# Rework of the opening phase (key and value projections, sum of squares of x, PSUM bank assignment, value staging) and of the staging layout at the start of the S5 phase

A Trainium2 kernel in raw Bass, reviewed for correctness before it was run.

## The reference

~~~python
import math
import jax, jax.numpy as jnp
from jax import lax
import numpy as np
D_MODEL = 1024
BATCH = 1
SEQ = 1024
DEPTH = 1
DEC_BATCH = 1
DEC_SEQ = 512
PAST_LEN = 128
D_S5 = D_MODEL // 2
S5_GROUP = 16
S5_GROUPS = D_S5 // S5_GROUP
S5_STATE = 64
N_DIR = 2
D_CONV = D_MODEL // 2
CONV_WIDTH = 3
N_MEM = 256
XATTN_HEADS = 4
XATTN_HEAD_DIM = D_MODEL // XATTN_HEADS
D_FF = -(-8 * D_MODEL // (3 * 256)) * 256
N_GATES = 2
D_IN = D_S5 + 3 * D_CONV + N_GATES * D_MODEL
EPS = 1e-6
DT_MIN = 1e-3
DT_MAX = 1e-1
kernel_name = "hybrid_s5_shortconv_memxattn_encoder"
def rmsnorm(x, g):
    xf = x.astype(jnp.float32)
    r = lax.rsqrt(jnp.mean(xf * xf, axis=-1, keepdims=True) + EPS)
    return (xf * r * g.astype(jnp.float32)).astype(x.dtype)
def s5_combine(e1, e2):
    a1, b1 = e1
    a2, b2 = e2
    return a1 * a2, a2 * b1 + b2
def s5_direction(u, a_re, a_im, log_dt, b_re, b_im, c_re, c_im, reverse):
    f32 = jnp.float32
    A = lax.complex(a_re.astype(f32), a_im.astype(f32))
    dt = jnp.exp(log_dt.astype(f32))[:, None]
    A_bar = jnp.exp(A * dt)
    Bm = lax.complex(b_re.astype(f32), b_im.astype(f32))
    B_bar = ((A_bar - 1.0) / A)[..., None] * Bm
    Cm = lax.complex(c_re.astype(f32), c_im.astype(f32))
    bu = jnp.einsum("gnp,blgp->blgn", B_bar, u.astype(jnp.complex64))
    a = jnp.broadcast_to(A_bar, bu.shape)
    _, h = lax.associative_scan(s5_combine, (a, bu), reverse=reverse, axis=1)
    return jnp.einsum("gpn,blgn->blgp", Cm, h).real
def hybrid_mixer(xn, w_in, b_gate, s5_a_re, s5_a_im, s5_log_dt, s5_b_re, s5_b_im,
                 s5_c_re, s5_c_im, s5_d, w_glu_a, w_glu_b, conv_w, w_conv_out, w_o):
    f32 = jnp.float32
    bsz, L, _ = xn.shape
    proj = jnp.einsum("bld,de->ble", xn, w_in)
    u_s5, x_c, gate_b, gate_c, g = jnp.split(
        proj, [D_S5, D_S5 + D_CONV, D_S5 + 2 * D_CONV, D_S5 + 3 * D_CONV], axis=-1)
    gates = jax.nn.sigmoid((g + b_gate).astype(f32))
    u = u_s5.astype(f32).reshape(bsz, L, S5_GROUPS, S5_GROUP)
    y = (s5_direction(u, s5_a_re[0], s5_a_im[0], s5_log_dt[0], s5_b_re[0], s5_b_im[0],
                      s5_c_re[0], s5_c_im[0], reverse=False)
         + s5_direction(u, s5_a_re[1], s5_a_im[1], s5_log_dt[1], s5_b_re[1], s5_b_im[1],
                        s5_c_re[1], s5_c_im[1], reverse=True))
    y = y.reshape(bsz, L, D_S5) + s5_d.astype(f32) * u_s5.astype(f32)
    y = jax.nn.gelu(y).astype(xn.dtype)
    s5_out = (y @ w_glu_a) * jax.nn.sigmoid(y @ w_glu_b)
    z = gate_c * x_c
    zp = jnp.pad(z, ((0, 0), (1, 1), (0, 0)))
    zc = conv_w[0] * zp[:, :-2] + conv_w[1] * zp[:, 1:-1] + conv_w[2] * zp[:, 2:]
    conv_out = (gate_b * zc) @ w_conv_out
    merged = gates[..., :D_MODEL] * s5_out.astype(f32) + gates[..., D_MODEL:] * conv_out.astype(f32)
    return merged.astype(xn.dtype) @ w_o
def memory_cross_attention(hn, mem, norm_mem_g, w_q, w_kv, w_xo):
    bsz, L, _ = hn.shape
    mn = rmsnorm(mem, norm_mem_g)
    q = (hn @ w_q).reshape(bsz, L, XATTN_HEADS, XATTN_HEAD_DIM)
    k, v = jnp.split(mn @ w_kv, 2, axis=-1)
    k = k.reshape(bsz, N_MEM, XATTN_HEADS, XATTN_HEAD_DIM)
    v = v.reshape(bsz, N_MEM, XATTN_HEADS, XATTN_HEAD_DIM)
    s = jnp.einsum("blhd,bmhd->bhlm", q, k).astype(jnp.float32) * (XATTN_HEAD_DIM ** -0.5)
    p = jax.nn.softmax(s, axis=-1).astype(v.dtype)
    o = jnp.einsum("bhlm,bmhd->blhd", p, v).reshape(bsz, L, D_MODEL)
    return o @ w_xo
def swiglu(hn, w_gate_up, w_down):
    gate, up = jnp.split(hn @ w_gate_up, 2, axis=-1)
    return (jax.nn.silu(gate) * up) @ w_down
def trunk(x, mem, norm_mix_g, w_in, b_gate, s5_a_re, s5_a_im, s5_log_dt, s5_b_re, s5_b_im,
          s5_c_re, s5_c_im, s5_d, w_glu_a, w_glu_b, conv_w, w_conv_out, w_o,
          norm_xattn_g, norm_mem_g, w_q, w_kv, w_xo, norm_ffn_g, w_gate_up, w_down,
          norm_final_g):
    h = x
    for l in range(DEPTH):
        xn = rmsnorm(h, norm_mix_g[l])
        h = h + hybrid_mixer(xn, w_in[l], b_gate[l], s5_a_re[l], s5_a_im[l], s5_log_dt[l],
                             s5_b_re[l], s5_b_im[l], s5_c_re[l], s5_c_im[l], s5_d[l],
                             w_glu_a[l], w_glu_b[l], conv_w[l], w_conv_out[l], w_o[l])
        hn = rmsnorm(h, norm_xattn_g[l])
        h = h + memory_cross_attention(hn, mem, norm_mem_g[l], w_q[l], w_kv[l], w_xo[l])
        hn = rmsnorm(h, norm_ffn_g[l])
        h = h + swiglu(hn, w_gate_up[l], w_down[l])
    return rmsnorm(h, norm_final_g)
def setup_inputs(seed: int = 0) -> dict:
    key = jax.random.key(seed)
    ks = jax.random.split(key, 32)
    f32 = jnp.float32
    nrm = lambda k, shape, scale: jax.random.normal(k, shape, f32) * scale
    gain = lambda k, shape: 1.0 + 0.02 * jax.random.normal(k, shape, f32)
    sd = (DEPTH, N_DIR, S5_GROUPS, S5_STATE)
    n_idx = jnp.arange(S5_STATE, dtype=f32)
    return {
        "x_prompt": nrm(ks[0], (BATCH, SEQ, D_MODEL), 1.0),
        "x_sample": nrm(ks[1], (DEC_BATCH, DEC_SEQ, D_MODEL), 1.0),
        "mem_prompt": nrm(ks[2], (BATCH, N_MEM, D_MODEL), 1.0),
        "mem_sample": nrm(ks[3], (DEC_BATCH, N_MEM, D_MODEL), 1.0),
        "norm_mix_g": gain(ks[4], (DEPTH, D_MODEL)),
        "w_in": nrm(ks[5], (DEPTH, D_MODEL, D_IN), D_MODEL ** -0.5),
        "b_gate": nrm(ks[6], (DEPTH, N_GATES * D_MODEL), 0.01),
        "s5_a_re": -0.5 + 0.01 * jax.random.normal(ks[7], sd, f32),
        "s5_a_im": math.pi * n_idx + 0.01 * jax.random.normal(ks[8], sd, f32),
        "s5_log_dt": jax.random.uniform(ks[9], (DEPTH, N_DIR, S5_GROUPS), f32,
                                        math.log(DT_MIN), math.log(DT_MAX)),
        "s5_b_re": nrm(ks[10], sd + (S5_GROUP,), (2 * S5_GROUP) ** -0.5),
        "s5_b_im": nrm(ks[11], sd + (S5_GROUP,), (2 * S5_GROUP) ** -0.5),
        "s5_c_re": nrm(ks[12], (DEPTH, N_DIR, S5_GROUPS, S5_GROUP, S5_STATE), (2 * S5_STATE) ** -0.5),
        "s5_c_im": nrm(ks[13], (DEPTH, N_DIR, S5_GROUPS, S5_GROUP, S5_STATE), (2 * S5_STATE) ** -0.5),
        "s5_d": nrm(ks[14], (DEPTH, D_S5), 1.0),
        "w_glu_a": nrm(ks[15], (DEPTH, D_S5, D_MODEL), D_S5 ** -0.5),
        "w_glu_b": nrm(ks[16], (DEPTH, D_S5, D_MODEL), D_S5 ** -0.5),
        "conv_w": nrm(ks[17], (DEPTH, CONV_WIDTH, D_CONV), CONV_WIDTH ** -0.5),
        "w_conv_out": nrm(ks[18], (DEPTH, D_CONV, D_MODEL), D_CONV ** -0.5),
        "w_o": nrm(ks[19], (DEPTH, D_MODEL, D_MODEL), D_MODEL ** -0.5),
        "norm_xattn_g": gain(ks[20], (DEPTH, D_MODEL)),
        "norm_mem_g": gain(ks[21], (DEPTH, D_MODEL)),
        "w_q": nrm(ks[22], (DEPTH, D_MODEL, D_MODEL), D_MODEL ** -0.5),
        "w_kv": nrm(ks[23], (DEPTH, D_MODEL, 2 * D_MODEL), D_MODEL ** -0.5),
        "w_xo": nrm(ks[24], (DEPTH, D_MODEL, D_MODEL), D_MODEL ** -0.5),
        "norm_ffn_g": gain(ks[25], (DEPTH, D_MODEL)),
        "w_gate_up": nrm(ks[26], (DEPTH, D_MODEL, 2 * D_FF), D_MODEL ** -0.5),
        "w_down": nrm(ks[27], (DEPTH, D_FF, D_MODEL), D_FF ** -0.5),
        "norm_final_g": gain(ks[28], (D_MODEL,)),
    }
def reference(x_prompt, x_sample, mem_prompt, mem_sample, norm_mix_g, w_in, b_gate,
              s5_a_re, s5_a_im, s5_log_dt, s5_b_re, s5_b_im, s5_c_re, s5_c_im, s5_d,
              w_glu_a, w_glu_b, conv_w, w_conv_out, w_o, norm_xattn_g, norm_mem_g,
              w_q, w_kv, w_xo, norm_ffn_g, w_gate_up, w_down, norm_final_g):
    weights = (norm_mix_g, w_in, b_gate, s5_a_re, s5_a_im, s5_log_dt, s5_b_re, s5_b_im,
               s5_c_re, s5_c_im, s5_d, w_glu_a, w_glu_b, conv_w, w_conv_out, w_o,
               norm_xattn_g, norm_mem_g, w_q, w_kv, w_xo, norm_ffn_g, w_gate_up, w_down,
               norm_final_g)
    y_prompt = trunk(x_prompt, mem_prompt, *weights)
    y_sample = trunk(x_sample, mem_sample, *weights)
    return (y_prompt, y_sample)
_drawn_inputs = setup_inputs
def setup_inputs(seed=0):
    import zlib
    import numpy as np
    out = dict(_drawn_inputs(seed))
    spreads = {}
    factors = {'norm_mix_g': 3.078,
     'b_gate': 8.0,
     's5_a_re': 64.0,
     's5_a_im': 28.424,
     's5_log_dt': 28.944,
     's5_b_re': 39.84,
     's5_b_im': 39.76,
     's5_c_re': 39.848,
     's5_c_im': 39.696,
     'norm_xattn_g': 8.0,
     'norm_mem_g': 8.0,
     'norm_ffn_g': 15.174,
     'norm_final_g': 7.449}
    for name, (base, spread) in spreads.items():
        noise = np.random.default_rng([zlib.crc32(name.encode()), seed]).standard_normal(out[name].shape)
        drawn = base * np.exp(spread * noise) if base else spread * noise
        out[name] = __import__('jax').numpy.asarray(drawn.astype(out[name].dtype))
    for name, factor in factors.items():
        out[name] = (out[name] * factor).astype(out[name].dtype)
    return out
~~~

## The kernel before

This version passed the check below.

Parts that the change does not touch are left out, as marked.

~~~python
import math
import concourse.bass as bass
from concourse import mybir
F32 = mybir.dt.float32
F32R = mybir.dt.float32r
I32 = mybir.dt.int32
ALU = mybir.AluOpType
ACT = mybir.ActivationFunctionType
AX = mybir.AxisListType
P = 128
D = 1024
KT = D // P
T_PROMPT, T_SAMPLE = 1024, 512
T = T_PROMPT + T_SAMPLE
BLK = 512
NB = T // BLK
NMEM = 256
M2 = 2 * NMEM
HEADS, HD = 4, 256
DH = 512
HT = DH // P
DFF = 2816
FT = DFF // P
EPS = 1e-6
SCALE = HD ** -0.5
GROUPS, GP, NS = 32, 16, 64
GD = 2 * GROUPS
C = 8
NC = T // C
NCP, NCS = T_PROMPT // C, T_SAMPLE // C
SLOTS = NC + 2
SLOT_S = NCP + 1
LAGS = 2 * C - 1
NPOW = C + 1
SLOTW = 1024
RING = 6
STAGES = [("kv", 16, 1), ("u", 4, 3), ("conv", 12, 3), ("co", 4, 6), ("gate", 16, 3), ("glu", 8, 6),
# ... lines 38 to 45 left out
CHUNKS = FT // 2
CH_SLOTS, CH_RES = 6, 4 * NB + 2 * 4 * NB
NSLOT = _n + CHUNKS * CH_SLOTS
LOG2E = 1.4426950408889634
LN2_HI, LN2_LO = 0.693359375, -2.12194440e-4
POOL_TILES = 2
QUAD = 4
WROW = 20 * GP
SCAN_STEPS = NCP
ROUND = 12582912.0
TWO_PI = (6.28125, 0.0019350051879882812, 3.0199159819185e-07)
# ... lines 57 to 70 left out
def build(nc, io, scratch):
# ... lines 72 to 78 left out
    FSQ = nc.alloc_sbuf_tensor_at("FSQ", [P, KT, T], F32, offset=base)
    XN = keep("XN", [2, KT, T], F32R)
    WR = keep("WR", [2, SLOTW])
    WHI = keep("WHI", [2, SLOTW], F32R)
    WLO = keep("WLO", [2, SLOTW], F32R)
    RB = keep("RB", [T])
# ... lines 85 to 93 left out
    LR = keep("LR", [GD])
    LI = keep("LI", [GD])
# ... lines 96 to 101 left out
    K = 1024
    def at(name, kb, shape, dt=F32):
        assert w0 + kb * K + 4 * math.prod(shape) <= nc.sbuf_usable_end, name
        return nc.alloc_sbuf_tensor_at(name, [P] + shape, dt, offset=w0 + int(kb * K))
    MN = at("MN", 0, [2, KT, M2], F32R)
    MEM = at("MEM", 32, [KT, M2])
    XS = at("XS", 48, [2, T])
    SQ = at("SQ", 60, [2, T])
    ACC = at("ACC", 72, [T])
    MACC = at("MACC", 78, [M2])
    MSQ = at("MSQ", 80, [2, M2])
    KVS = at("KVS", 32, [2, M2])
    RM = at("RM", 84, [M2])
    NT0 = at("NT0", 86, [BLK])
    PA = at("PA", 88, [16, GD])
    BX, BY, CX, CY, BBX, BBY = (at(n, 36 + 2 * i, [GROUPS, GP]) for i, n in
                                enumerate(("BX", "BY", "CX", "CY", "BBX", "BBY")))
    PVR, PVI, PWR, PWI = (at(n, 64.5 + 2.25 * i, [NPOW, GD]) for i, n in
                          enumerate(("PVR", "PVI", "PWR", "PWI")))
    PR, PI = at("PR", 76, [NPOW, GD]), at("PI", 78.25, [NPOW, GD])
    TB = at("TB", 76, [2, 4 * NPOW * GP])
    TC = at("TC", 80.5, [2, 4 * NPOW * GP])
    TX = at("TX", 85, [4 * NPOW * GP])
    UB = at("UB", 48, [2, C, NC])
    CIN = at("CIN", 0, [HT, 2, T], F32R)
    XC = at("XC", 48, [T + 1])
    Z = at("Z", 54.25, [T + 3])
    TT = at("TT", 60.5, [2, BLK])
    COS = at("COS", 72.5, [2, T])
    H = at("H", 0, [SLOTS, GD])
    U = at("U", 48.5, [GROUPS, NC])
    VT = at("VT", 72.5, [2, 4 * P])
    LL = at("LL", 76.5, [2, 2, LAGS * GP])
    DM = at("DM", 80.5, [GROUPS, GP])
    VN = at("VN", 84.5, [2, 4, P])
    WK = at("WK", 88.5, [2, 4, P])
    BBL = at("BBL", 92.5, [2, 4, GP])
    S1, S2 = at("S1", 91, [2, GD]), at("S2", 92, [2, GD])
    TG = at("TG", 72.5, [2, BLK])
    GS = at("GS", 76.5, [T])
    WO = [at(f"WO{n}", kb, [QUAD, 2, P]) for n, kb in enumerate((82.5, 72.5))]
    ML = [at(f"ML{n}", kb, [QUAD, P]) for n, kb in enumerate((86.5, 76.5))]
    YHL = at("YHL", 0, [2, HT, T], F32R)
    YL = at("YL", 48.5, [HT, C, NC])
    G1L, G2L, COL = at("G1L", 48, [2, T]), at("G2L", 60, [2, T]), at("COL", 72, [2, T])
    SB = at("SB", 84, [T])
    HR = at("HR", 0, [KT, T])
    SQ2 = at("SQ2", 48, [2, T])
    ACC2 = at("ACC2", 82, [T])
    NT = at("NT", 88, [BLK])
    QS = at("QS", 66, [2, T])
    XR = at("XR", 66, [2, T])
    KL = at("KL", 48, [2, 2, M2])
    VL = at("VL", 56, [2, 2, 4, P])
    PB = at("PB", 64, [2, 4, NMEM])
    PT = at("PT", 72, [2, 2, BLK])
    QL = at("QL", 80, [2, 2, BLK])
    AF = at("AF", 48, [2, 2, T], F32R)
    SG = at("SG", 72, [T])
    TF = at("TF", 78, [2, BLK])
    U_d, CO_d, G_d, V_d, W_d, BB_d, L_d, M_d, Y_d, KV_d, Q_d = (
        scratch[k] for k in ("U", "CO", "G", "V", "W", "BB", "L", "M", "Y", "KV", "Q"))
    K_d = KV_d[0:KT]
    VV_d = KV_d[KT:2 * KT].rearrange("e p (m d) -> e p m d", d=P)
    VBANKS = [(2, 3, 4, 5), (0, 1, 6, 7)]
    PS = [nc.alloc_psum_tensor(f"bank{i}", [P, BLK], F32) for i in range(8)]
    sem = {}
    def S(name):
        if name not in sem:
            sem[name] = nc.alloc_semaphore(name)
        return sem[name]
    raw = [S("raw_even"), S("raw_odd")]
    whi, wlo = S("weights_hi"), S("weights_lo")
    res, evac = S("results"), S("evacuated")
    def loop(eng, times):
        return eng.Fori(0, times)
    block = nc.Block()
    block.__enter__()
    def zcols(b):
        return slice(b * BLK + (b == 2), (b + 1) * BLK + (b == 2))
    def blk(b):
        return slice(b * BLK, (b + 1) * BLK)
    def bank(q):
        return PS[(q - RES0["u"]) % RING]
    def sums_bank(norm, b):
        return PS[0] if norm == 3 and b == 2 else PS[6 + b % 2]
    def one(a, i):
        return a[:, i] if isinstance(i, int) else a[:, bass.ds(i, 1)].rearrange(
            {3: "p o a -> p (o a)", 4: "p o a b -> p (o a) b"}[len(a.shape)])
    def tile_of(a, i):
        return a[i] if isinstance(i, int) else a[bass.ds(i, 1)].rearrange("o p t -> p (o t)")
    @block.sync
    def _(sp):
        def weights(n, parity, i=0):
            if not (isinstance(i, int) and n + 2 * i < 2):
                sp.wait_ge(wlo, n - 1 + 2 * i)
            sp.dma_start(WR[:, parity, :], tile_of(io["W_all"], n + 2 * i)).then_inc(raw[parity], 16)
# ... lines 199 to 211 left out
        def keys(i, more_x):
            for par in range(2):
                n = 2 * i + par
                weights(SLOT0["kv"] + par + 2, par, i)
                if more_x:
                    sp.wait_ge(S("x_lo"), n + 1)
                    sp.wait_ge(S("x_acc"), n + 1)
                    sp.dma_start(XS[:, par, :], tile_of(io["xT"], n + 2)).then_inc(S(f"x_in{par}"), 16)
                sp.wait_ge(evac, n + 1)
                sp.dma_start(tile_of(KV_d, n), KVS[:, par, :]).then_inc(S(f"kv_stored{par}"), 16)
        with loop(nc.sync, 3) as i:
            keys(i, True)
        keys(3, False)
        def store_values(half):
            for m in range(M2 // P):
                n = KT + 4 * half + m
                sp.wait_ge(evac, n + 1)
                sp.dma_start(VV_d[4 * half:4 * half + 4, :, m, :].rearrange("e p d -> p e d"),
                             KVS[:, n % 2, :].rearrange("p (e d) -> p e d", d=P)).then_inc(S(f"kv_stored{n % 2}"), 16)
        for j in range(8):
            weights(SLOT0["kv"] + KT + j + 2, j % 2)
            if j == 4:
                store_values(0)
        store_values(1)
        for j in range(4):
            weights(SLOT0["u"] + j + 2, j % 2)
            sp.wait_ge(evac, RES0["u"] + NB * (j + 1))
            sp.dma_start(U_d[j * P:(j + 1) * P], UB[:, j % 2]).then_inc(S(f"u_stored{j % 2}"), 16)
        with loop(nc.sync, 6) as i:
            for par in range(2):
                weights(SLOT0["conv"] + par + 2, par, i)
        u_rows = U_d.rearrange("(g p) s c -> p s g c", p=GP)
        for j in range(4):
# ... lines 245 to 252 left out
            for e in range(2):
                sp.wait_ge(evac, RES0["co"] + 6 * j + 3 * (e + 1))
                sp.dma_start(CO_d[2 * j + e], COS[:, e, :]).then_inc(S(f"co_stored{e}"), 16)
        for par in range(2):
            sp.wait_ge(S(f"tables_stored{par}"), 2 * 4 * 32)
# ... lines 258 to 353 left out
        for par in range(2):
            sp.wait_ge(S(f"kv_stored{par}"), 128)
            sp.wait_ge(S(f"q_stored{par}"), 16)
        for n in range(2):
            load_memory(n)
        sp.wait_ge(S("rms"), 2 * NB)
        for n in range(2):
            load_queries(n)
# ... lines 362 to 378 left out
        for b in range(NB):
            for k in range(0, KT, 2):
                if k >= POOL_TILES:
                    sp.wait_ge(S("y_out"), (KT - POOL_TILES) * b + k + 2 - POOL_TILES)
                else:
                    sp.wait_ge(S("y_out_pool"), POOL_TILES * (b + 1))
                sp.dma_start(io["yT"][k:k + 2, :, blk(b)].rearrange("k p t -> p k t"), HR[:, k:k + 2, blk(b)]
                             ).then_inc(S("out_stored"), 16)
        sp.wait_ge(S("out_stored"), 16 * NB * KT // 2)
    @block.gpsimd
    def _(pool):
        step = Count(S("pool_step"))
        def then(ins):
            step.up(ins)
            pool.wait_ge(step.sem, step.n)
        def tt(out, a, b, op):
            then(nc.gpsimd.tensor_tensor(out, a, b, op))
        pool.wait_ge(S("consts_in"), 7 * 16)
        pool.wait_ge(S("params_made"), 1)
        pool.wait_ge(S("rms"), NB)
        AR, AI, CR, CI, CIS = (PA[:, j, :] for j in (3, 4, 5, 6, 7))
        T1, T2 = TX[:, 0:GD], TX[:, GD:2 * GD]
        plus, minus = sgn[:, 0:1], sgn[:, 1:2]
        step.up(nc.gpsimd.memset(PR[:, 0, :], 1.0))
        then(nc.gpsimd.memset(PI[:, 0, :], 0.0))
        for k in range(1, NPOW):
            tt(T1, PR[:, k - 1, :], AR, ALU.mult)
            tt(T2, PI[:, k - 1, :], AI, ALU.mult)
            tt(PR[:, k, :], T1, T2, ALU.subtract)
            tt(T1, PR[:, k - 1, :], AI, ALU.mult)
# ... lines 409 to 419 left out
        for d in range(2):
            if d:
                pool.wait_ge(S("bb_stored"), 16)
            for dst, src in ((BX, "BX"), (BY, "BY"), (CX, "CX"), (CY, "CY")):
                pool.dma_start(dst[:], io[src][d]).then_inc(S("bc_in"), 16)
            pool.wait_ge(S("bc_in"), 64 * (d + 1))
            cr, ci = (a[:, d * GROUPS:(d + 1) * GROUPS].unsqueeze(2).to_broadcast([P, GROUPS, GP])
                      for a in (CR, CIS))
# ... lines 428 to 433 left out
            tt(BBY[:], BBY[:], bt, ALU.subtract)
            pool.dma_start(BB_d[d], BBX[:]).then_inc(S("bb_stored"), 16)
            with loop(nc.gpsimd, 4) as i:
                step.enter(i, 8)
                for par in range(2):
# ... lines 439 to 447 left out
                    v, w = cut(TB[:, par, :], C), cut(TC[:, par, :], NPOW)
                    pool.wait_ge(S(f"tables_stored{par}"), 32 * (4 * d + i))
                    tt(v, values(BBX, C), powers(PVR, C), ALU.mult)
                    tt(cut(TX, C), values(BBY, C), powers(PVI, C), ALU.mult)
                    nc.gpsimd.tensor_tensor(v, v, cut(TX, C), ALU.add).then_inc(S("tables_made"), 1)
                    pool.wait_ge(S("tables_made"), made + 1)
                    pool.dma_start(V_d[:, bass.ds(g0, 4), d, :],
                                   TB[:, par, 0:4 * P].rearrange("p (g c) -> p g c", g=4)
                                   ).then_inc(S(f"tables_stored{par}"), 16)
                    tt(w, values(CX, NPOW), powers(PWR, NPOW), ALU.mult)
                    tt(cut(TX, NPOW), values(CY, NPOW), powers(PWI, NPOW), ALU.mult)
                    nc.gpsimd.tensor_tensor(w, w, cut(TX, NPOW), ALU.add).then_inc(S("tables_made"), 1)
                    pool.wait_ge(S("tables_made"), made + 2)
                    pool.dma_start(W_d[:, bass.ds(g0, 4), NPOW * GP * d:NPOW * GP * (d + 1)],
                                   TC[:, par, :].rearrange("p (g c) -> p g c", g=4)
                                   ).then_inc(S(f"tables_stored{par}"), 16)
                step.leave(4)
        with loop(nc.gpsimd, 4) as i:
            for b in range(2):
                pool.wait_ge(S(f"glu_in{b}"), 48 * (i + 1))
                nc.gpsimd.tensor_tensor(G2L[:, b, :], G2L[:, b, :], COL[:, b, :], ALU.mult
                                        ).then_inc(S("gated_conv"), 1)
        pool.wait_ge(S("gained"), POOL_TILES)
        for b in range(NB):
            pool.wait_ge(S("rms"), NB * 3 + b + 1)
            for k in range(POOL_TILES):
                h = HR[:, k, blk(b)]
                nc.gpsimd.tensor_tensor(h, h, RB[:, blk(b)], ALU.mult).then_inc(S("y_out_pool"), 1)
    @block.tensor
    def _(pe):
        def product(out, w, x, first, last):
            pe_mm = nc.tensor.matmul
            pe_mm(out, w[1], x[0], start=first, stop=False)
            pe_mm(out, w[0], x[1], start=False, stop=False)
            return pe_mm(out, w[0], x[0], start=False, stop=last)
        def wts(par, c):
            return WHI[:, par, c * P:(c + 1) * P], WLO[:, par, c * P:(c + 1) * P]
        def xin(k, b):
            return XN[:, 0, k, blk(b)], XN[:, 1, k, blk(b)]
        def dense(q, i, each, par, tiles, ins):
            for r, (cols, b) in enumerate((t, b) for t in tiles for b in range(NB)):
                pe.wait_ge(evac, q + r - RING + 1 + each * i)
                for k, c in enumerate(cols):
                    last = product(bank(q + r)[:], wts(par, c), ins(k, b), k == 0, k == len(cols) - 1)
                last.then_inc(res, 1)
        def last_pair(name, norm):
# ... lines 494 to 498 left out
            for k in range(KT):
                for b in range(NB):
                    if k == 0:
                        pe.wait_ge(evac, q + b - RING + 1)
                    last = product(bank(q + b)[:], wts(1, k), xin(k, b), k == 0, k == KT - 1)
                    if k == KT - 1:
                        last.then_inc(res, 1)
                if k < KT - 1:
                    last.then_inc(S("xn_free"), 1)
        def slots(name, times, tiles, ins, first=0):
            per = NB * len(tiles)
            with nc.tensor.Fori(first, times) as i:
                for par in range(2):
                    pe.wait_ge(wlo, SLOT0[name] + par + 1 + 2 * i)
                    dense(RES0[name] + per * par, i, 2 * per, par, tiles, ins)
        K8 = [list(range(KT))]
        K4 = [list(range(HT)), list(range(HT, 2 * HT))]
        def first_pair(name, ready, norm=None):
            q = RES0[name]
            pe.wait_ge(wlo, SLOT0[name] + 1)
            pe.wait_ge(evac, q + NB - RING)
            for k in range(KT):
                pe.wait_ge(*ready(k))
                for b in range(NB):
                    last = product(bank(q + b)[:], wts(0, k), xin(k, b), k == 0, k == KT - 1)
                    if k == KT - 1:
                        last.then_inc(res, 1)
            if norm is not None:
                sums(norm, ACC2, range(2))
            pe.wait_ge(wlo, SLOT0[name] + 2)
            q += NB
            for b in range(NB):
                pe.wait_ge(evac, q + b - RING + 1)
                for k in range(KT):
                    last = product(bank(q + b)[:], wts(1, k), xin(k, b), k == 0, k == KT - 1)
                last.then_inc(res, 1)
                if norm is not None and b == 0:
                    sums(norm, ACC2, range(2, NB))
        def first_half_pair(name, ready, ins):
# ... lines 538 to 548 left out
        def sums(norm, acc, blocks=range(NB)):
            if norm:
                pe.wait_ge(S("squares_added"), KT * norm)
            else:
                pe.wait_ge(S("x_acc"), KT)
            for b in blocks:
                if b == 2 and norm < 3:
                    pe.wait_ge(S("rms"), NB * norm + 1)
                nc.tensor.matmul(sums_bank(norm, b)[:], ones[:], acc[:, blk(b)], start=True, stop=True
                                 ).then_inc(S("sums"), 1)
        def key(i, par):
            n = 2 * i + par
            pe.wait_ge(wlo, n + 1)
            if not isinstance(i, int) or i:
                pe.wait_ge(evac, n - 1)
            for k in range(KT):
                if n == 0 if isinstance(i, int) else False:
                    pe.wait_ge(S("mem_lo"), k + 1)
                last = product(PS[par][:], wts(par, k), (MN[:, 0, k, :], MN[:, 1, k, :]), k == 0, k == KT - 1)
            last.then_inc(res, 1)
        def value(half, j):
            par = j % 2
            pe.wait_ge(wlo, KT + 4 * half + j + 1)
            for m in range(M2 // P):
                rows = slice(m * P, (m + 1) * P)
                for kk in range(2):
                    k, cols = 2 * j + kk, slice(kk * BLK, (kk + 1) * BLK)
                    last = product(PS[VBANKS[half][m]][:], (MN[:, 0, k, rows], MN[:, 1, k, rows]),
                                   (WHI[:, par, cols], WLO[:, par, cols]), k == 0, k == KT - 1)
            last.then_inc(res, 1)
        key(0, 0)
        pe.wait_ge(S("consts_in"), 7 * 16)
        pe.wait_ge(S("mem_acc"), KT)
        nc.tensor.matmul(PS[6][:], ones[:], MACC[:], start=True, stop=True).then_inc(S("mem_sums"), 1)
        for m in range(M2 // P):
            last = nc.tensor.matmul(PS[7][:, m:m + 1], MACC[:, m * P:(m + 1) * P], ones[:, 0:1],
                                    start=True, stop=True)
        last.then_inc(S("mem_sums"), 1)
        key(0, 1)
        with nc.tensor.Fori(1, 4) as i:
            key(i, 0)
            key(i, 1)
        pe.wait_ge(S("mem_rms"), 2)
        sums(0, ACC)
        for half in range(2):
            if half:
                pe.wait_ge(evac, KT)
                pe.wait_ge(S("rms"), NB)
            for j in range(4):
                value(half, j)
        pe.wait_ge(evac, RES0["u"])
        first_pair("u", lambda k: (S("x_lo"), k + 1))
        slots("u", 2, K8, xin, first=1)
        slots("conv", 6, K8, xin)
        cin = lambda k, b: (CIN[:, k, 0, blk(b)], CIN[:, k, 1, blk(b)])
        first_half_pair("co", lambda k: (S("cin_lo"), NB * (k + 1)), cin)
        slots("co", 2, K4, cin, first=1)
        pe.wait_ge(evac, RES0["gate"])
        pe.wait_ge(S("u_in"), 128)
        def s5a(i):
            for par in range(2):
                it = 2 * i + par
                pe.wait_ge(S(f"s5a_in{par}"), 48 * (i + 1))
                for j in range(4):
                    last = nc.tensor.transpose(PS[par][:, j * P:(j + 1) * P], VN[:, par, j, :], ident[:])
                last.then_inc(S("v_turned"), 1)
                if not isinstance(i, int):
# ... lines 616 to 725 left out
        def down(c, part, each_q):
# ... lines 727 to 729 left out
            for e0 in (0, 2):
                for k in range(2):
                    for r, (e, b) in enumerate((e, b) for e in (e0, e0 + 1) for b in range(NB)):
                        n = q + 3 * e0 + r
                        if k == 0:
                            pe.wait_ge(evac, n - RING + 1 + CH_RES * c)
                        pe.wait_ge(S("act_lo"), NB * k + b + 1 + 2 * NB * c)
                        last = product(bank(n)[:], wts(par, 2 * e + k), (AF[:, 0, k, blk(b)], AF[:, 1, k, blk(b)]),
# ... lines 738 to 754 left out
    def _(act):
# ... lines 756 to 764 left out
        def root(out, in_):
            return nc.scalar.activation(out, in_, ACT.Abs_reciprocal_sqrt, scale=1.0 / D, bias=epsc[:, 0:1])
        def roots(norm):
            for b in range(NB):
                act.wait_ge(S("sums"), NB * norm + b + 1)
# ... lines 770 to 773 left out
        for k in range(KT):
            if k % 2 == 0:
                act.wait_ge(S(f"mem_in{k // 2}"), 16)
            copy(MN[:, 0, k, :], MEM[:, k, :], gains[:, 1, k:k + 1]).then_inc(S("mem_hi"), 1)
            if k >= 2:
                act.wait_ge(S("mem_acc"), k - 1)
            nc.scalar.activation(MSQ[:, k % 2, :], MEM[:, k, :], ACT.Square).then_inc(S("mem_sq"), 1)
        def x_tile(i, par):
            n = 2 * i + par
            act.wait_ge(S(f"x_in{par}"), 16 * (i + 1))
            apart()
            copy(one(XN[:, 0], n), XS[:, par, :], gains[:, 0, bass.ds(n, 1)]).then_inc(S("x_hi"), 1)
            if not isinstance(i, int):
                act.wait_ge(S("x_acc"), n - 1)
            nc.scalar.activation(SQ[:, par, :], XS[:, par, :], ACT.Square).then_inc(S("x_sq"), 1)
        act.wait_ge(raw[1], 16)
        copy(WHI[:, 1, :], WR[:, 1, :]).then_inc(whi, 1)
        act.wait_ge(S("consts_in"), 7 * 16)
        act.wait_ge(S("mem_sums"), 1)
        root(RM[:], PS[6][:]).then_inc(S("mem_root"), 1)
        act.wait_ge(S("mem_sums"), 2)
        root(rcol[:], PS[7][:, 0:4]).then_inc(S("mem_root"), 1)
        x_tile(0, 0)
        hi(2, 1)
        x_tile(0, 1)
        with nc.scalar.Fori(1, 4) as i:
            hi(1, 0, i, 2)
            x_tile(i, 0)
            hi(2, 1, i, 2)
            x_tile(i, 1)
        roots(0)
        for j in range(8):
            hi(KT + j + 1, KT + j)
            if j == 4:
                act.wait_ge(S("angles"), 2)
                nc.scalar.activation(PA[:, 9, :], PA[:, 9, :], ACT.Sin).then_inc(S("sines"), 1)
                nc.scalar.activation(PA[:, 10, :], PA[:, 10, :], ACT.Sin).then_inc(S("sines"), 1)
        def hi_pair(name, i, each, par):
            hi(SLOT0[name] + par + 1, RES0[name] + each * par, i, 2 * each)
        for j in range(4):
            hi(SLOT0["u"] + j + 1, RES0["u"] + NB * j)
        with loop(nc.scalar, 2) as i:
            for par in range(2):
                act.wait_ge(S(f"kv_stored{par}"), 128 * i)
            for jj in range(2):
                j = 2 * i + jj
# ... lines 820 to 838 left out
        def states_away(it, src, d, signal):
            dst = H[:, :, bass.ds(d * GROUPS + 2 * it, 2)].rearrange("p s g -> p g s")
            src = src[:, 0:2 * NC].rearrange("p (g c) -> p g c", g=2)
            for lo, n, c in ((1, NCP, 0), (SLOT_S + 1, NCS, NCP)):
                copy(dst[:, :, lo:lo + n], src[:, :, c:c + n]).then_inc(signal, 1)
        def s5a(i):
            for par in range(2):
                it = 2 * i + par
                act.wait_ge(S("v_turned"), it + 1)
                if not isinstance(i, int):
                    act.wait_ge(S("states_bwd"), it - 1)
                copy(VT[:, par, :], PS[par][:]).then_inc(S("v_staged"), 1)
                act.wait_ge(S("states_fwd"), it + 1)
                apart()
                states_away(it, PS[2 + par], 0, S("h_fwd"))
        for e in range(2):
            act.wait_ge(S(f"co_stored{e}"), 64)
        s5a(0)
        with nc.scalar.Fori(1, 8) as i:
            s5a(i)
        def gate(i):
            for par in range(2):
                hi_pair("gate", i, NB, par)
                act.wait_ge(S("gate_stored"), 32 * i + 16 * par)
                copy(bcol[:, par:par + 1], bgate[:, bass.ds(2 * i + par, 1)]).then_inc(S("bias"), 1)
                act.wait_ge(S("bias"), 2 * i + par + 1)
                for b in range(NB):
                    n = NB * par + b
                    act.wait_ge(evac, RES0["gate"] + n + 1 + 2 * NB * i)
# ... lines 868 to 987 left out
    def _(dve):
        step = Count(S("vector_step"))
        def then(ins):
            step.up(ins)
            dve.wait_ge(step.sem, step.n)
        V = nc.vector
        def tt(out, a, b, op):
            then(V.tensor_tensor(out, a, b, op))
        def ts(out, a, s1, s2, op0, op1=None):
            then(V.tensor_scalar(out, a, s1, s2, op0, op1) if op1 is not None
                 else V.tensor_scalar(out, a, s1, None, op0))
        def lo(m, di_i=0):
            par = m % 2
            dve.wait_ge(whi, m + 1 + di_i)
# ... lines 1002 to 1005 left out
        def newton(r, total, scratch):
# ... lines 1007 to 1010 left out
            return V.tensor_tensor(r, r, t, ALU.mult)
        def reciprocals(norm):
            for b in range(NB):
                dve.wait_ge(S("root"), NB * norm + b + 1)
                newton(RB[:, blk(b)], sums_bank(norm, b)[:], NT if norm else NT0).then_inc(S("rms"), 1)
                dve.wait_ge(S("rms"), NB * norm + b + 1)
        A_RE, A_IM, DT, AR, AI, CR, CI, CIS, E, X9, X10, X11, X12, X13, X14, X15 = (PA[:, j, :] for j in range(16))
        def exp_range(x):
# ... lines 1019 to 1033 left out
        def parameters(part):
# ... lines 1035 to 1039 left out
            elif part == 2:
# ... lines 1041 to 1046 left out
                ts(AI, AI, 3.1415925, -3.1415925, ALU.min, ALU.max)
                V.tensor_scalar(X9, AI, 1.0, None, ALU.mult).then_inc(S("angles"), 1)
                V.tensor_scalar(X10, AI, 0.5, None, ALU.mult).then_inc(S("angles"), 1)
            elif part == 3:
                exp_range(AR)
            elif part == 4:
                exp_series(E)
            elif part == 5:
# ... lines 1055 to 1058 left out
                tt(AI, E, X9, ALU.mult)
                ts(X11, AR, -1.0, None, ALU.add)
                tt(X12, A_RE, A_RE, ALU.mult)
                tt(X13, A_IM, A_IM, ALU.mult)
                tt(X12, X12, X13, ALU.add)
                then(V.reciprocal(X12, X12))
            elif part == 6:
                tt(X13, X11, A_RE, ALU.mult)
                tt(X14, AI, A_IM, ALU.mult)
                tt(X13, X13, X14, ALU.add)
                tt(CR, X13, X12, ALU.mult)
                tt(X13, AI, A_RE, ALU.mult)
                tt(X14, X11, A_IM, ALU.mult)
                tt(X13, X13, X14, ALU.subtract)
                V.tensor_tensor(CI, X13, X12, ALU.mult).then_inc(S("params_made"), 1)
        V.memset(MACC[:], 0.0).then_inc(S("cleared"), 1)
        V.memset(ACC[:], 0.0).then_inc(S("cleared"), 1)
        dve.wait_ge(S("cleared"), 2)
        lo(0)
        dve.wait_ge(S("gains_in"), 16)
        for k in range(KT):
            dve.wait_ge(S("mem_hi"), k + 1)
            V.scalar_tensor_tensor(out=MN[:, 1, k, :], in0=MEM[:, k, :], scalar=gains[:, 1, k:k + 1],
                                   in1=MN[:, 0, k, :].bitcast(F32), op0=ALU.mult, op1=ALU.subtract
                                   ).then_inc(S("mem_lo"), 1)
            if k:
                dve.wait_ge(S("mem_acc"), k)
            dve.wait_ge(S("mem_sq"), k + 1)
            V.tensor_tensor(MACC[:], MACC[:], MSQ[:, k % 2, :], ALU.add).then_inc(S("mem_acc"), 1)
        lo(1)
        def kv(i, par):
            n = 2 * i + par
            dve.wait_ge(res, n + 1)
            dve.wait_ge(S(f"kv_stored{par}"), 16 * i)
            V.tensor_tensor(KVS[:, par, :], PS[par][:], RM[:], ALU.mult).then_inc(evac, 1)
        def x_tile(i, par):
            n = 2 * i + par
            dve.wait_ge(S("x_hi"), n + 1)
            V.scalar_tensor_tensor(out=one(XN[:, 1], n), in0=XS[:, par, :], scalar=gains[:, 0, bass.ds(n, 1)],
                                   in1=one(XN[:, 0], n).bitcast(F32), op0=ALU.mult, op1=ALU.subtract
                                   ).then_inc(S("x_lo"), 1)
            dve.wait_ge(S("x_sq"), n + 1)
            dve.wait_ge(S("x_acc"), n)
            V.tensor_tensor(ACC[:], ACC[:], SQ[:, par, :], ALU.add).then_inc(S("x_acc"), 1)
        dve.wait_ge(S("mem_root"), 1)
        newton(RM[:], PS[6][:], NT0).then_inc(S("mem_rms"), 1)
        dve.wait_ge(S("mem_rms"), 1)
        dve.wait_ge(S("mem_root"), 2)
        newton(rcol[:], PS[7][:, 0:4], NT0).then_inc(S("mem_rms"), 1)
        dve.wait_ge(S("mem_rms"), 2)
        x_tile(0, 0)
        kv(0, 0)
        lo(2)
        x_tile(0, 1)
        kv(0, 1)
        with V.Fori(1, 4) as i:
            lo(1, 2 * i)
            x_tile(i, 0)
            kv(i, 0)
            lo(2, 2 * i)
            x_tile(i, 1)
            kv(i, 1)
        reciprocals(0)
        for j in range(8):
            lo(KT + j + 1)
            if j % 4 == 3:
                for m in range(M2 // P):
                    n = KT + j - 3 + m
                    dve.wait_ge(res, KT + j + 1)
                    dve.wait_ge(S(f"kv_stored{n % 2}"), 16 * (n // 2))
                    V.tensor_scalar(KVS[:, n % 2, :], PS[VBANKS[j // 4][m]][:], rcol[:, m:m + 1], None, ALU.mult
                                    ).then_inc(evac, 1)
            parameters(j)
        def take(q, i=0, each=0):
            dve.wait_ge(res, q + 1 + each * i)
            return bank(q)[:]
        for j in range(4):
            lo(SLOT0["u"] + j + 1)
            if j >= 2:
                dve.wait_ge(S(f"u_stored{j % 2}"), 16)
            for b in range(NB):
                src = take(RES0["u"] + NB * j + b)
                V.tensor_tensor(UB[:, j % 2, :, b * 64:(b + 1) * 64].rearrange("p s c -> p c s"),
                                src.rearrange("p (c s) -> p c s", s=C),
                                RB[:, blk(b)].rearrange("p (c s) -> p c s", s=C), ALU.mult).then_inc(evac, 1)
        for par in range(2):
            dve.wait_ge(S(f"u_stored{par}"), 32)
        for col in (0, T_PROMPT + 1, T + 2):
            step.up(V.memset(Z[:, col:col + 1], 0.0))
        dve.wait_ge(step.sem, step.n)
        with loop(V, 2) as i:
            step.enter(i, 2)
            for jj in range(2):
# ... lines 1152 to 1194 left out
        def conv_out(i):
            for par in range(2):
                lo(SLOT0["co"] + par + 1, 2 * i)
                for e in range(2):
                    dve.wait_ge(S(f"co_stored{e}"), 32 * i + 16 * par)
                    for b in range(NB):
                        V.tensor_copy(COS[:, e, blk(b)], take(RES0["co"] + 6 * par + 3 * e + b, i, 12)
# ... lines 1202 to 1207 left out
        for e in range(2):
            dve.wait_ge(S(f"co_stored{e}"), 64)
        tt(DM[0:GP], ident[0:GP, 0:GP].unsqueeze(1).to_broadcast([GP, GROUPS, GP]),
           s5d[0:GP, :].unsqueeze(2).to_broadcast([GP, GROUPS, GP]), ALU.mult)
        for slot in (0, SLOT_S):
            then(V.memset(H[:, slot, :], 0.0))
        def s5a(i):
            for par in range(2):
# ... lines 1216 to 1220 left out
                lag0 = LL[0:GP, par, :, (C - 1) * GP:C * GP]
                V.tensor_tensor(lag0, lag0, DM[0:GP, bass.ds(2 * it, 2), :], ALU.add).then_inc(S("lags_staged"), 1)
                dve.wait_ge(S("states_bwd"), it + 1)
                dst = H[:, :, bass.ds(GROUPS + 2 * it, 2)].rearrange("p s g -> p g s")
# ... lines 1225 to 1314 left out
        def residual(name, norm, first):
            def pair(i):
                for par in range(2):
# ... lines 1318 to 1321 left out
                    for b in range(NB):
                        src = take(RES0[name] + NB * par + b, i, 2 * NB)
                        h = one(HR, j)[:, blk(b)]
                        V.tensor_tensor(h, src, XR[:, par, blk(b)] if first else h, ALU.add).then_inc(evac, 1)
                    if par or not isinstance(i, int):
                        add_squares(norm, j - 1, SQ2[:, 1 - par, :])
# ... lines 1328 to 1331 left out
            def last(j):
                for b in range(NB):
# ... lines 1334 to 1336 left out
                    h = HR[:, j, blk(b)]
                    V.tensor_tensor(h, src, XR[:, j % 2, blk(b)] if first else h, ALU.add).then_inc(evac, 1)
            def split(k):
                dve.wait_ge(S("hn_hi"), KT * (norm - 1) + k + 1)
# ... lines 1341 to 1370 left out
        def maxima(n):
            par = n % 2
            for half in range(2):
                dve.wait_ge(S("scores"), 2 * n + half + 1)
                lts = slice(2 * half, 2 * half + 2)
                then(V.reduce_max(smx[:, par, lts], PS[2 * par + half][:].rearrange("p (l m) -> p l m", l=2), AX.X))
                V.tensor_scalar(snm[:, par, lts], smx[:, par, lts], -SCALE, None, ALU.mult).then_inc(S("maxima"), 1)
        def probs(n):
            par = n % 2
# ... lines 1380 to 1448 left out
        for b in range(NB):
            dve.wait_ge(S("root"), NB * 3 + b + 1)
            newton(RB[:, blk(b)], sums_bank(3, b)[:], NT).then_inc(S("rms"), 1)
            dve.wait_ge(S("rms"), NB * 3 + b + 1)
            for k in range(POOL_TILES, KT):
                h = HR[:, k, blk(b)]
# ... lines 1455 to 1457 left out
def kernel(**inputs):
# ... lines 1459 to 1508 left out
    for name, v in arrays.items():
        arrays[name] = np.ascontiguousarray(v)
        io[name] = nc.dram_tensor(name, v.shape, F32, kind="ExternalInput").ap()
    io["yT"] = nc.dram_tensor("yT", (KT, P, T), F32, kind="ExternalOutput").ap()
# ... lines 1513 to 1515 left out
    scratch = {k: nc.dram_tensor(f"scratch_{k}", s, F32).ap() for k, s in shapes.items()}
# ... lines 1517 to 1521 left out
~~~

## The change

The change shortens the opening phase by taking work and waits off the critical engines. The sum of squares of x moves from the vector engine to GpSimd. Keys 2 and 3 get their own PSUM banks, and the values get a four-slot staging buffer `VVS`. The first value product, and the split of the next weights, are placed ahead of the norm reduction so the tensor engine has work meanwhile. `LL` and `DM` move into the second half of `COS`, and the scalar engine now starts on `VT` once the first half is stored.

~~~diff
--- before.py
+++ after.py
@@ -110,8 +110,9 @@
     ACC = at("ACC", 72, [T])
     MACC = at("MACC", 78, [M2])
     MSQ = at("MSQ", 80, [2, M2])
     KVS = at("KVS", 32, [2, M2])
+    VVS = at("VVS", 48, [4, M2])
     RM = at("RM", 84, [M2])
     NT0 = at("NT0", 86, [BLK])
     PA = at("PA", 88, [16, GD])
     BX, BY, CX, CY, BBX, BBY = (at(n, 36 + 2 * i, [GROUPS, GP]) for i, n in
@@ -130,10 +131,10 @@
     COS = at("COS", 72.5, [2, T])
     H = at("H", 0, [SLOTS, GD])
     U = at("U", 48.5, [GROUPS, NC])
     VT = at("VT", 72.5, [2, 4 * P])
-    LL = at("LL", 76.5, [2, 2, LAGS * GP])
-    DM = at("DM", 80.5, [GROUPS, GP])
+    LL = at("LL", 78.5, [2, 2, LAGS * GP])
+    DM = at("DM", 82.5, [GROUPS, GP])
     VN = at("VN", 84.5, [2, 4, P])
     WK = at("WK", 88.5, [2, 4, P])
     BBL = at("BBL", 92.5, [2, 4, GP])
     S1, S2 = at("S1", 91, [2, GD]), at("S2", 92, [2, GD])
@@ -162,9 +163,9 @@
     U_d, CO_d, G_d, V_d, W_d, BB_d, L_d, M_d, Y_d, KV_d, Q_d = (
         scratch[k] for k in ("U", "CO", "G", "V", "W", "BB", "L", "M", "Y", "KV", "Q"))
     K_d = KV_d[0:KT]
     VV_d = KV_d[KT:2 * KT].rearrange("e p (m d) -> e p m d", d=P)
-    VBANKS = [(2, 3, 4, 5), (0, 1, 6, 7)]
+    VBANKS = [(2, 3, 0, 1), (4, 5, 6, 7)]
     PS = [nc.alloc_psum_tensor(f"bank{i}", [P, BLK], F32) for i in range(8)]
     sem = {}
     def S(name):
         if name not in sem:
@@ -182,8 +183,10 @@
     def blk(b):
         return slice(b * BLK, (b + 1) * BLK)
     def bank(q):
         return PS[(q - RES0["u"]) % RING]
+    def key_bank(i, par):
+        return PS[par + 2 * (isinstance(i, int) and i == 1)]
     def sums_bank(norm, b):
         return PS[0] if norm == 3 and b == 2 else PS[6 + b % 2]
     def one(a, i):
         return a[:, i] if isinstance(i, int) else a[:, bass.ds(i, 1)].rearrange(
@@ -226,9 +229,9 @@
             for m in range(M2 // P):
                 n = KT + 4 * half + m
                 sp.wait_ge(evac, n + 1)
                 sp.dma_start(VV_d[4 * half:4 * half + 4, :, m, :].rearrange("e p d -> p e d"),
-                             KVS[:, n % 2, :].rearrange("p (e d) -> p e d", d=P)).then_inc(S(f"kv_stored{n % 2}"), 16)
+                             VVS[:, m, :].rearrange("p (e d) -> p e d", d=P)).then_inc(S(f"kv_stored{n % 2}"), 16)
         for j in range(8):
             weights(SLOT0["kv"] + KT + j + 2, j % 2)
             if j == 4:
                 store_values(0)
@@ -392,8 +395,15 @@
             step.up(ins)
             pool.wait_ge(step.sem, step.n)
         def tt(out, a, b, op):
             then(nc.gpsimd.tensor_tensor(out, a, b, op))
+        then(nc.gpsimd.memset(ACC[:], 0.0))
+        with loop(nc.gpsimd, 4) as i:
+            for par in range(2):
+                n = 2 * i + par
+                pool.wait_ge(S("x_sq"), n + 1)
+                pool.wait_ge(S("x_acc"), n)
+                nc.gpsimd.tensor_tensor(ACC[:], ACC[:], SQ[:, par, :], ALU.add).then_inc(S("x_acc"), 1)
         pool.wait_ge(S("consts_in"), 7 * 16)
         pool.wait_ge(S("params_made"), 1)
         pool.wait_ge(S("rms"), NB)
         AR, AI, CR, CI, CIS = (PA[:, j, :] for j in (3, 4, 5, 6, 7))
@@ -515,9 +525,9 @@
         K4 = [list(range(HT)), list(range(HT, 2 * HT))]
         def first_pair(name, ready, norm=None):
             q = RES0[name]
             pe.wait_ge(wlo, SLOT0[name] + 1)
-            pe.wait_ge(evac, q + NB - RING)
+            pe.wait_ge(evac, q - 4 if name == "u" else q + NB - RING)
             for k in range(KT):
                 pe.wait_ge(*ready(k))
                 for b in range(NB):
                     last = product(bank(q + b)[:], wts(0, k), xin(k, b), k == 0, k == KT - 1)
@@ -558,14 +568,14 @@
                                  ).then_inc(S("sums"), 1)
         def key(i, par):
             n = 2 * i + par
             pe.wait_ge(wlo, n + 1)
-            if not isinstance(i, int) or i:
+            if not isinstance(i, int):
                 pe.wait_ge(evac, n - 1)
             for k in range(KT):
                 if n == 0 if isinstance(i, int) else False:
                     pe.wait_ge(S("mem_lo"), k + 1)
-                last = product(PS[par][:], wts(par, k), (MN[:, 0, k, :], MN[:, 1, k, :]), k == 0, k == KT - 1)
+                last = product(key_bank(i, par)[:], wts(par, k), (MN[:, 0, k, :], MN[:, 1, k, :]), k == 0, k == KT - 1)
             last.then_inc(res, 1)
         def value(half, j):
             par = j % 2
             pe.wait_ge(wlo, KT + 4 * half + j + 1)
@@ -584,20 +594,22 @@
             last = nc.tensor.matmul(PS[7][:, m:m + 1], MACC[:, m * P:(m + 1) * P], ones[:, 0:1],
                                     start=True, stop=True)
         last.then_inc(S("mem_sums"), 1)
         key(0, 1)
-        with nc.tensor.Fori(1, 4) as i:
+        key(1, 0)
+        key(1, 1)
+        with nc.tensor.Fori(2, 4) as i:
             key(i, 0)
             key(i, 1)
+        pe.wait_ge(evac, KT)
+        value(0, 0)
         pe.wait_ge(S("mem_rms"), 2)
         sums(0, ACC)
-        for half in range(2):
-            if half:
-                pe.wait_ge(evac, KT)
-                pe.wait_ge(S("rms"), NB)
-            for j in range(4):
-                value(half, j)
-        pe.wait_ge(evac, RES0["u"])
+        for j in range(1, 4):
+            value(0, j)
+        pe.wait_ge(S("rms"), NB)
+        for j in range(4):
+            value(1, j)
         first_pair("u", lambda k: (S("x_lo"), k + 1))
         slots("u", 2, K8, xin, first=1)
         slots("conv", 6, K8, xin)
         cin = lambda k, b: (CIN[:, k, 0, blk(b)], CIN[:, k, 1, blk(b)])
@@ -800,11 +812,12 @@
             hi(1, 0, i, 2)
             x_tile(i, 0)
             hi(2, 1, i, 2)
             x_tile(i, 1)
-        roots(0)
         for j in range(8):
             hi(KT + j + 1, KT + j)
+            if j == 0:
+                roots(0)
             if j == 4:
                 act.wait_ge(S("angles"), 2)
                 nc.scalar.activation(PA[:, 9, :], PA[:, 9, :], ACT.Sin).then_inc(S("sines"), 1)
                 nc.scalar.activation(PA[:, 10, :], PA[:, 10, :], ACT.Sin).then_inc(S("sines"), 1)
@@ -850,10 +863,9 @@
                 copy(VT[:, par, :], PS[par][:]).then_inc(S("v_staged"), 1)
                 act.wait_ge(S("states_fwd"), it + 1)
                 apart()
                 states_away(it, PS[2 + par], 0, S("h_fwd"))
-        for e in range(2):
-            act.wait_ge(S(f"co_stored{e}"), 64)
+        act.wait_ge(S("co_stored0"), 64)
         s5a(0)
         with nc.scalar.Fori(1, 8) as i:
             s5a(i)
         def gate(i):
@@ -1071,10 +1083,9 @@
                 tt(X14, X11, A_IM, ALU.mult)
                 tt(X13, X13, X14, ALU.subtract)
                 V.tensor_tensor(CI, X13, X12, ALU.mult).then_inc(S("params_made"), 1)
         V.memset(MACC[:], 0.0).then_inc(S("cleared"), 1)
-        V.memset(ACC[:], 0.0).then_inc(S("cleared"), 1)
-        dve.wait_ge(S("cleared"), 2)
+        dve.wait_ge(S("cleared"), 1)
         lo(0)
         dve.wait_ge(S("gains_in"), 16)
         for k in range(KT):
             dve.wait_ge(S("mem_hi"), k + 1)
@@ -1089,18 +1100,15 @@
         def kv(i, par):
             n = 2 * i + par
             dve.wait_ge(res, n + 1)
             dve.wait_ge(S(f"kv_stored{par}"), 16 * i)
-            V.tensor_tensor(KVS[:, par, :], PS[par][:], RM[:], ALU.mult).then_inc(evac, 1)
+            V.tensor_tensor(KVS[:, par, :], key_bank(i, par)[:], RM[:], ALU.mult).then_inc(evac, 1)
         def x_tile(i, par):
             n = 2 * i + par
             dve.wait_ge(S("x_hi"), n + 1)
             V.scalar_tensor_tensor(out=one(XN[:, 1], n), in0=XS[:, par, :], scalar=gains[:, 0, bass.ds(n, 1)],
                                    in1=one(XN[:, 0], n).bitcast(F32), op0=ALU.mult, op1=ALU.subtract
                                    ).then_inc(S("x_lo"), 1)
-            dve.wait_ge(S("x_sq"), n + 1)
-            dve.wait_ge(S("x_acc"), n)
-            V.tensor_tensor(ACC[:], ACC[:], SQ[:, par, :], ALU.add).then_inc(S("x_acc"), 1)
         dve.wait_ge(S("mem_root"), 1)
         newton(RM[:], PS[6][:], NT0).then_inc(S("mem_rms"), 1)
         dve.wait_ge(S("mem_rms"), 1)
         dve.wait_ge(S("mem_root"), 2)
@@ -1110,29 +1118,39 @@
         kv(0, 0)
         lo(2)
         x_tile(0, 1)
         kv(0, 1)
-        with V.Fori(1, 4) as i:
+        lo(3)
+        x_tile(1, 0)
+        kv(1, 0)
+        lo(4)
+        x_tile(1, 1)
+        kv(1, 1)
+        with V.Fori(2, 4) as i:
             lo(1, 2 * i)
             x_tile(i, 0)
             kv(i, 0)
             lo(2, 2 * i)
             x_tile(i, 1)
             kv(i, 1)
-        reciprocals(0)
         for j in range(8):
             lo(KT + j + 1)
+            if j == 0:
+                reciprocals(0)
             if j % 4 == 3:
                 for m in range(M2 // P):
                     n = KT + j - 3 + m
                     dve.wait_ge(res, KT + j + 1)
-                    dve.wait_ge(S(f"kv_stored{n % 2}"), 16 * (n // 2))
-                    V.tensor_scalar(KVS[:, n % 2, :], PS[VBANKS[j // 4][m]][:], rcol[:, m:m + 1], None, ALU.mult
+                    if j > 3:
+                        dve.wait_ge(S(f"kv_stored{n % 2}"), 16 * (KT // 2 + 2))
+                    V.tensor_scalar(VVS[:, m, :], PS[VBANKS[j // 4][m]][:], rcol[:, m:m + 1], None, ALU.mult
                                     ).then_inc(evac, 1)
             parameters(j)
         def take(q, i=0, each=0):
             dve.wait_ge(res, q + 1 + each * i)
             return bank(q)[:]
+        for par in range(2):
+            dve.wait_ge(S(f"kv_stored{par}"), 128)
         for j in range(4):
             lo(SLOT0["u"] + j + 1)
             if j >= 2:
                 dve.wait_ge(S(f"u_stored{j % 2}"), 16)
~~~

## The check

The check is the build for the chip, then a run in the instruction-level simulator with its race detector on. The run must end, and the outputs must be finite and agree with the reference within bounds. The ways it can end:

A. it passes
B. a data race: two accesses to the same memory (SBUF, PSUM or DRAM) that nothing orders, a PSUM bank conflict among them
C. a semaphore race: a wait that different increments can meet, or an increment or clear that is not ordered with a wait and can change what the wait sees
D. deadlock or hang: instructions wait on each other for ever, whether the build finds the cycle, the simulator stops, or the run times out
E. NaN or inf turns up in an output or on the way
F. wrong values: finite, but they differ from the reference by more than the check allows
G. a read of memory that was never written or still holds another tile's data, or an access out of bounds
H. the build refuses the kernel: no space, an operand or instruction that the hardware rules do not allow, or a check of the builder such as low-precision accumulation
I. the chip stops the program with an error

## The review, before the run

**PSUM banks, keys.** `key_bank` gives keys 0..3 banks 0, 1, 2, 3, so those need no evacuation wait. In `Fori(2, 4)`, key n waits `evac >= n - 1`. Key 4 on bank 0 needs evac 1 and waits for 3; key 6 on bank 0 needs evac 5 and waits for 5; key 7 on bank 1 needs 6 and waits for 6. The vector engine unrolls i = 1 in the same way, so both sides name the same banks.

**PSUM banks, values and u.**
- Half 0 uses banks 2, 3, 0, 1 after `pe.wait_ge(evac, KT)`, when all eight keys are out.
- `sums(0, ACC)` uses banks 6 and 7 after `mem_rms >= 2`. The open value groups sit in other banks.
- Half 1 uses banks 4..7 after `rms >= NB`, so both readers of 6 and 7 are finished.
- `first_pair("u")` writes banks 0, 1, 2 after `evac >= 12`, which is exactly half 0.
- Its second slot writes banks 3, 4, 5 after evac 14, 15, 16. These banks are free at 10, 13 and 14.

**Deadlock around the norm.** The tensor engine stops in `sums` at b = 2 for `rms >= 1`. That needs `roots(0)` and `reciprocals(0)`, which now follow `hi(9, 8)` and `lo(9)`. `hi(9, 8)` needs res 8 and raw slot 9. SP loads slot 9 after `wlo >= 8`, which does not depend on the sums. `value(0, 0)` needs `wlo >= 9`, produced by `lo(8)` inside the loop. No cycle.

**Sum of squares on GpSimd.** The `memset` is followed by a wait on `pool_step`. Eight adds each wait `x_sq >= n + 1` and `x_acc >= n`, so `x_acc` reaches 8, as `sums` requires. The scalar engine rewrites `SQ[par]` only after `x_acc >= n - 1`. SP refills `XS` after both `x_lo` and `x_acc`. `Count` merely starts one higher. `cleared` now totals 1 and is waited at 1.

**`VVS` at 48..56 KB over `XS` (48..60).** The vector engine no longer waits on `x_sq`, so the scalar engine's last `Square` reads of `XS` need another edge. It exists: x_sq 8, x_acc 8, sums, root, then `reciprocals(0)` at j = 0, before the first `VVS` write at j = 3. The vector engine's own `XS` reads precede its waits on `rms`.

**`kv_stored`.** Each parity gets four key stores (64), two half-0 stores (96) and two half-1 stores (128). Two half-0 stores may now share a semaphore in flight. The wait is 16 * (4 + 2) = 96, the full total issued by then, so partial counts cannot meet it. Half-1 stores start only after their evacuation. `UB` (48..60) is guarded by the new waits for 128.

**`COS`, `VT`, `LL`, `DM`.** `COS[0]` is 72.5..78.5 and `COS[1]` is 78.5..84.5. `VT` (72.5..76.5) lies in `COS[0]`, so `co_stored0 >= 64` suffices for the scalar engine. `LL` (78.5..82.25) and `DM` (82.5..84.5) lie in `COS[1]`, and the vector engine still waits for both stores. Scalar writes to `H` over `CIN` are covered by `v_turned`, because the tensor engine waits `evac >= RES0["gate"]` first.

**Least trusted place.** `DM` used to share bytes with `GS`; it now shares 82.5..84.5 with `WO0` (82.5..86.5). The load of `WO0` is in omitted code. `WO0` already overlapped `VN`, so it must come after the transposes. The last read of `DM` is the add that raises `lags_staged`, and the `LL` stores must wait for that. If one in-order queue issues those stores and then the `WO0` load, the order holds. A load gated on `v_turned` alone and issued before the last lag store would race.

**Numerics and legality.** The additions keep their order in fp32, GpSimd touches SBUF only, and the new allocation stays below existing ones.

Chances: A 0.86, B 0.06, C 0.02, D 0.03, E 0.005, F 0.01, G 0.005, H 0.01, I 0.

Forecast: A.

## The result

The version passed the check.

## Which parts matter

Each of these was run through the same check:

- the change without its part at lines 588 to 855 (from `with nc.tensor.Fori(1, 4) as i:`) of the kernel before: read memory that it had not written, or went out of bounds ("RuntimeError: Attempt to read data for psum tensor bank2 (id: 3) accessed memory that's uninitialized")
- the change without its part at lines 1075 to 1102 (from `V.memset(ACC[:], 0.0).then_inc(S("cleared"), 1)`) of the kernel before: failed with a data race ("RaceCondition: Single-core race (core 0) / WRITE(ACC_75) without proper synchronization with prior op WRITE(ACC_75) which is Pool instruction #5, but this WRITE is only synchronized with Pool instructions through #4. / Prior Instruction I-817 :  PL Memset out=[dt.float32@ACC_75_set:[[1536, 128], [1, 1536]]] mode=Const constant=0  update:S[pool_step]++1")

## Why

**One bank map on two engines.** `key_bank` returns `PS[par + 2 * (isinstance(i, int) and i == 1)]`, so the bank depends on whether the trip is unrolled. The tensor engine calls `key(1, 0)` and `key(1, 1)` before `Fori(2, 4)`. The vector engine likewise calls `kv(1, 0)` and `kv(1, 1)` before its own `Fori(2, 4)`.

The run without the part at lines 588 to 855, which also puts back the old order of values and norm and the old `co_stored` waits, decides this. There the tensor engine keeps `Fori(1, 4)`, in which `i` is never an int, so key 2 goes to bank 0. The vector engine still reads `key_bank(1, 0)`, which is bank 2, and the run stopped with "Attempt to read data for psum tensor bank2 (id: 3) accessed memory that's uninitialized".

**One owner for `ACC`.** GpSimd clears it with `then(nc.gpsimd.memset(ACC[:], 0.0))` and adds eight squares. Each add waits `x_sq >= n + 1` and `x_acc >= n`, so `x_acc` ends at 8, as `sums` expects.

The run without the part at lines 1075 to 1102 brought the vector engine's clear and adds back beside GpSimd's. It failed with "WRITE(ACC_75) without proper synchronization with prior op WRITE(ACC_75)", the earlier write being the Pool memset. The same part holds the `kv` line that reads `key_bank`, but the race on `ACC` came first. `x_acc` would also have been raised by two engines; no message shown concerns that.

**Banks from keys to values to u.** Half 0 takes banks 2, 3, 0, 1 after `pe.wait_ge(evac, KT)`. The sums use banks 6 and 7, and half 1 takes 4 to 7 only after `pe.wait_ge(S("rms"), NB)`. `RES0["u"]` is 16, so u starts on banks 0, 1, 2, and `q - 4` is 12, the count after half 0. The second u slot waits for 14, 15, 16, while its banks 3, 4, 5 are free at 10, 13, 14. With half 1 still on banks 0 and 1, a wait for 12 would have let u overwrite unread values (not run).

**`VVS` at 48 to 56 KB.** It lies over `XS` (48 to 60). The scalar engine's last square of `XS` leads through `x_sq`, `x_acc`, `sums` and `root` to `reciprocals(0)` at j = 0, ahead of the first `VVS` write at j = 3. `UB` lies over `VVS`, so the loop `dve.wait_ge(S(f"kv_stored{par}"), 128)` was added before it. Without it, a `UB` write could meet a store still reading `VVS` (not run).

**Shared store semaphores.** Per parity there are four key stores (64) and two half-0 stores (96). Half 1 waits for `16 * (KT // 2 + 2)`, which is 96. At the first half-1 write of each parity that is the full total that can have been issued; at the second the count has already been reached.

**Moving the norm.** The body of `hi` is in lines left out; by its arguments `hi(9, 8)` needs the weights of slot 9, whose load waits for `wlo` 8, and `res` 8, from key 7. Neither depends on the sums, so `roots(0)` can follow it without a cycle. The tensor engine's stop at `rms >= 1` is released by scalar and vector work that does not wait on later matmuls.

**`COS` halves.** `VT` ends at 76.5 and lies within `COS[0]`, which ends at 78.5. `LL` and `DM` lie in `COS[1]`, and the vector engine still waits for both stores. Had `LL` stayed at 76.5, it would have straddled both halves.

**Not settled.** No single wait of the new version was removed on its own. The order of the `WO0` load after the last read of `DM` is in lines left out; only the pass of the whole version speaks for it. Nothing shown says whether the version is faster.

## On a chip

A pass shows that the semaphores order the accesses the race detector saw; it gives no chip timing and does not show that the moved adds save time. The Trainium skill's page "PSUM — Partial Sum Buffer" says that two engines on one bank and quadrant at once raise an error, so the new bank hand-overs rest on the same waits there. No chip run is shown.

## The review in hindsight

The forecast of A was right. The deciding steps were the bank table carried from keys through values to u, and the remark that "The vector engine unrolls i = 1 in the same way, so both sides name the same banks". The first run with a part left out broke that agreement, along with other pieces of the same part, and failed at bank 2.

The review also checked the order of GpSimd's clear and adds on `ACC` and that `x_acc` reaches 8. It did not spell out that the vector engine's old clear had to go along with its adds, which the second run brings out, but its note that `cleared` now totals 1 covers the line.

Its least trusted place, `DM` under `WO0`, was a real new overlap whose guard lies in lines left out. Leaving weight on B for it was sound. The whole version passed with the race detector on, so no race was reported there.

The treatment of `kv_stored` was careful where it mattered: it compared the threshold with the total issued, rather than with the number of one store.

## What to carry to other kernels

When a helper picks a bank by whether the loop index is a Python int, check that producer and consumer unroll the same trips; the run with one side left looping read a bank that nobody had written. When an accumulator moves to another engine, check where its clear and every add now run, since a leftover writer that no wait orders with the new engine races even if each engine orders its own work. When several DMAs in flight share a semaphore, compare each wait with the whole total that can have been issued before it is met: the Trainium skill's page "DMA: Bandwidth & Descriptors" warns that a smaller count can be filled by a later transfer, and advises one semaphore per slot in flight.
